# Two-layer trunk: attention, gated short convolution, output projections and per-layer gates

A Trainium2 kernel in raw Bass, and a series of changes to it. Each change is traced through the code, then its result is given.

The kernel carries 512 tokens of width 1024 through two layers: the first attends over eight head pairs, the second runs a gated short convolution, and each is followed by an output projection and a per-layer gate. The tensor engine takes numbered projection steps that alternate between the banks `ps_pj[0]` and `ps_pj[1]`, and the float32 factors of these steps are each split into a rounded part and a remainder. The scalar engine rounds weights and activations, takes the squares, `Exp` and `Tanh`, while the vector engine forms remainders, scales results and updates `xT`, and the GpSimd engine forms further weight remainders. Weights pass through two raw buffers and a ring of four places. All order between engines comes from counted semaphores: `pj_done` and `pj_free` for the banks, `act_ready` for activation tiles, `w_ready` for weights, `acc_done` and `ms_done` for the norm sums.

## The inputs

The reference program's inputs, by name, type and shape:

~~~text
x: float32 [1, 512, 1024]
p: float32 [2, 1, 512, 256]
attn_w_in: float32 [1, 1024, 4112]
attn_b_f: float32 [1, 16]
attn_w_out: float32 [1, 1024, 1024]
conv_w_in: float32 [1, 1024, 4096]
conv_kernel: float32 [1, 3, 1024]
conv_w_out: float32 [1, 1024, 1024]
norm_pre: float32 [2, 1024]
norm_post: float32 [2, 1024]
pe_norm: float32 [2, 1024]
pe_w_gate: float32 [2, 1024, 1024]
pe_w_proj: float32 [2, 256, 1024]
~~~

## The kernel

This version passes the check below. Parts that the changes do not touch are left out, as marked.

~~~python
from contextlib import ExitStack
import numpy as np
import concourse.bass as bass
from concourse import mybir
F32 = mybir.dt.float32
F32R = mybir.dt.float32r
ALU = mybir.AluOpType
ACT = mybir.ActivationFunctionType
P = 128
SEQ = 512
D = 1024
KT = D // P
TT = SEQ // P
HEADS = 16
DH = D // HEADS
PAIRS = HEADS // 2
PLE = 256
PLE_KT = PLE // P
TAPS = 3
EPS = 1e-6
MASKED = -1e30
RING = 4
RAW = 2
LOGIT_BUFS = 4
PT_STEP = (TT - 1) * P
PLE_STEPS = KT // 2
WIDE = 2
STEP_QKVZ = 0
TAIL_STEPS = 2 * (KT - 1) + PLE_STEPS
STEP_OUT = [STEP_QKVZ + 4 * PAIRS, STEP_QKVZ + 4 * PAIRS + TAIL_STEPS + 4 * KT]
STEP_PLE = [s + KT - 1 for s in STEP_OUT]
STEP_GATE = [s + PLE_STEPS for s in STEP_PLE]
STEP_CONV = STEP_OUT[0] + TAIL_STEPS
SLOT_QKVZ = 0
SLOT_OUT = [SLOT_QKVZ + 4 * PAIRS, SLOT_QKVZ + 4 * PAIRS + 6 * KT]
SLOT_GATE = [s + KT for s in SLOT_OUT]
SLOT_CONV = SLOT_GATE[0] + KT
SLOTS = SLOT_GATE[1] + KT
PLE_AFTER = [6, 8]
F_PART = 32
TR_BANKS = 3
SUM_IN_PSUM = 3
USE_V = 0
USE_T = -8
ACT_H = [0, 3 * KT]
ACT_U = [KT, 4 * KT]
ACT_G = [2 * KT, 5 * KT]
SCORE_AT = {0: 0, 1: 1, 2: 2, 3: 3, 6: 4, 7: 5, 8: 6, 9: 7}
TRANSPOSE_AT = {3: 0, 4: 1, 5: 2, 6: 3, 9: 4, 10: 5, 11: 6, 12: 7}
PV_AT = {8: 0, 13: 1}
SUM_AT = {9: 0, 14: 1}
WEIGHTS_AT = 2
V_AT = 14
GROUPS = 16
PLE_COPY_AT = {1: [0], 2: [1], 3: [3]}
PLE_COPY_BEHIND = {2: [2]}
P_AT = 4
NORM_AFTER = KT - 3
SUMS = {1: [0], 3: [2, 1], 5: [4]}
MEANS = {3: 3, 5: 4}
TURN_0_WEIGHTS = {5: [0], 8: [1], 14: [2, 3]}
WARM = 11
LO_TILES = 2
def wait(eng, sem, count):
    if not isinstance(count, int) or count > 0:
        eng.wait_ge(sem, count)
def stream(slot):
    return slot + sum(slot > s + after for s in SLOT_OUT for after in PLE_AFTER)
def ple_stream(l, k):
    return stream(SLOT_OUT[l] + PLE_AFTER[k]) + 1
def tile_step(first, m):
    return first + m - (m > WIDE)
def trunk(nc, xT_in, pT_in, weights, f_in, b_f_in, pre_in, post_in, pe_in, taps_in, outT):
    negc_dram = nc.dram_tensor("negc_scratch", [HEADS, SEQ], F32).ap()
    ctx = ExitStack()
    with ctx:
        def sb(name, shape, dt=F32, at=ctx):
            return at.enter_context(nc.sbuf_tensor(name, shape, dt))
        def sem(name):
            return ctx.enter_context(nc.semaphore(name))
# ... lines 81 to 83 left out
        w_raw = [sb(f"w_raw{i}", [P, KT, P]) for i in range(RAW)]
        w_hi = [sb(f"w_hi{i}", [P, KT, P], F32R) for i in range(RING)]
        w_lo = [sb(f"w_lo{i}", [P, KT, P], F32R) for i in range(RING)]
        ident = sb("ident", [P, P])
        future = sb("future", [P, P])
        mean_f = sb("mean_f", [P, P])
        g_pre = sb("g_pre", [P, 2, KT])
        g_post = sb("g_post", [P, 2, KT])
        g_pe = sb("g_pe", [P, 2, KT])
        taps = sb("taps", [P, TAPS, KT])
        rs = sb("rs", [P, SEQ])
        b_f = sb("b_f", [HEADS, 1])
        gap = sb("gap", [P, LOGIT_BUFS])
# ... lines 97 to 124 left out
        w_ple_hi = sb("w_ple_hi", [P, PLE_KT, D], F32R, late)
        w_ple_lo = sb("w_ple_lo", [P, PLE_KT, D], F32R, late)
        p_in = sb("p_in", [P, PLE_KT, SEQ], at=late)
        p_hi = sb("p_hi", [P, PLE_KT, SEQ], F32R, late)
        p_lo = sb("p_lo", [P, PLE_KT, SEQ], F32R, late)
        rs2 = sb("rs2", [P, SEQ], at=late)
        g_raw = [sb(f"g_raw{i}", [P, SEQ], at=late) for i in range(2)]
        t_a = [sb(f"t_a{i}", [P, SEQ], at=late) for i in range(2)]
        t_b = [sb(f"t_b{i}", [P, SEQ], at=late) for i in range(2)]
        late.close()
        norms.close()
        attn = ExitStack()
        logit = [sb(f"logit{i}", [P, SEQ], at=attn) for i in range(LOGIT_BUFS)]
# ... lines 138 to 150 left out
        ps_pj = [ctx.enter_context(nc.psum_tensor(f"ps_pj{i}", [P, SEQ], F32)) for i in range(2)]
        ps_sc = [ctx.enter_context(nc.psum_tensor(f"ps_sc{i}", [P, SEQ], F32)) for i in range(2)]
        ps_tr = [ctx.enter_context(nc.psum_tensor(f"ps_tr{i}", [P, SEQ], F32)) for i in range(TR_BANKS)]
        ps_o = ctx.enter_context(nc.psum_tensor("ps_o", [P, SEQ], F32))
# ... lines 155 to 199 left out
        u_ready = sem("u_ready")
        p_hi_done = sem("p_hi_done")
        p_ready = sem("p_ready")
        sq_ready = sem("sq_ready")
        acc_done = sem("acc_done")
        ms_done = sem("ms_done")
        ln_done = sem("ln_done")
        rs_ready = sem("rs_ready")
        rs_kept = sem("rs_kept")
        wide_done = sem("wide_done")
        g_scaled = sem("g_scaled")
        x_new = sem("x_new")
        v_self = sem("v_self")
# ... lines 213 to 218 left out
        def count(c, per, m0, jj):
            return c + per * m0 + 2 * per * jj
        def halved(c, per, m0, jj):
            return (c + per * m0) // 2 + per * jj
        def tr_uses(c, m0, jj):
            return c // TR_BANKS + 9 // TR_BANKS * (m0 + 2 * jj)
# ... lines 225 to 231 left out
        def parts(l, m):
            n = 2 if l == 1 and m == KT - 1 else 1
            return [slice(i * SEQ // n, (i + 1) * SEQ // n) for i in range(n)]
# ... lines 235 to 270 left out
            def turn(m):
                load_bias(m, 0)
                load_slot(6 + 4 * m, 6)
                load_slot(7 + 4 * m, 7)
                load_bias(m, 1)
                load_slot(8 + 4 * m, 8)
                load_slot(9 + 4 * m, 9)
# ... lines 278 to 309 left out
            def weight_lo(slot, place):
                pool.wait_ge(w_hi_done, slot + stream(place) - place + 1)
                if place in [slot + 4 for slot in SLOT_GATE]:
                    pool.wait_ge(w_ready, stream(place))
                for k in range(0, KT, LO_TILES):
                    tiles = slice(k, k + LO_TILES)
                    last = nc.gpsimd.tensor_tensor(w_lo[place % RING][:, tiles], w_raw[stream(place) % RAW][:, tiles],
                                                   w_hi[place % RING][:, tiles], ALU.subtract)
                last.then_inc(w_ready, 1)
# ... lines 319 to 323 left out
            def turn(m):
                weight_lo(3 + 4 * m, 3)
                weight_lo(4 + 4 * m, 4)
                mask(m, 0)
                weight_lo(5 + 4 * m, 5)
                weight_lo(6 + 4 * m, 6)
                mask(m, 1)
# ... lines 331 to 356 left out
        def _(act):
            def weight_hi(slot, place):
                position = stream(place)
                act.wait_ge(w_loaded[position % RAW], 16 * (position // RAW + 1) + (16 // RAW) * (slot - place))
                if place >= RING:
                    act.wait_ge(pj_done, last_step(place - RING) + 1 + (slot - place))
                nc.scalar.copy(w_hi[place % RING][:], w_raw[position % RAW][:]).then_inc(w_hi_done, 1)
            def ple_weight_hi(l, k):
                position = ple_stream(l, k)
# ... lines 366 to 368 left out
            def log_exp_tables():
                nc.scalar.preload_act_table_set("natural_log_exp_and_others")
            log_exp_tables()
            act.wait_ge(g_loaded[0], 16)
            for k in range(KT):
# ... lines 374 to 376 left out
                if k == 0:
                    act.wait_ge(f_loaded, 16)
                    nc.scalar.copy(f_w[:, :, 0:F_PART], f_raw[:]).then_inc(f_hi_done, 1)
                nc.scalar.activation(x_sq[k][:], xT[:, k, :], ACT.Square).then_inc(x_sq_act, 1)
            weight_hi(0, 0)
            def norm_scale(n, out, power=-0.5):
                act.wait_ge(ms_done, n + 1)
                nc.scalar.activation(ln_ms[:], ps_o[:], ACT.Ln, bias=EPS).then_inc(ln_done, 1)
                act.wait_ge(ln_done, n + 1)
                nc.scalar.activation(out, ln_ms[:], ACT.Exp, scale=power).then_inc(rs_ready, 1)
            def norm_keep():
                nc.scalar.activation(rs[:], ln_ms[:], ACT.Exp, scale=-0.5).then_inc(rs_kept, 1)
            act.wait_ge(f_done, 1)
            nc.scalar.copy(f_half[:], ps_sc[0][F_PART:F_PART + HEADS, :]).then_inc(f_half_done, 1)
            norm_scale(0, rs[:])
            weight_hi(1, 1)
            act.wait_ge(g_loaded[1], 16)
# ... lines 394 to 401 left out
            def score_exp(u, m0, jj):
                act.wait_ge(logit_ready, count(u + 1 - 8, 8, m0, jj))
                b, n = u % LOGIT_BUFS, (u % TT + 1) * P
                nc.scalar.activation(logit[b][:, 0:n], logit[b][:, 0:n], ACT.Exp, scale=-1.0, bias=nmax[:, b:b + 1],
                                     accum_out=rsum[:, b:b + 1]).then_inc(exp_done, 1)
            def pt_round(u, m0, jj):
                n = USE_T + 9 * m0 + u
                act.wait_ge(tr_done, count(USE_T + u + 1, 9, m0, jj))
                if u % TT == 0:
                    wait(act, pv_done, count(u // TT - 2, 2, m0, jj))
                i = u % TT
                nc.scalar.copy(causal(pt_hi, i), ps_tr[n % TR_BANKS][:, 0:(i + 1) * P].rearrange("p (k c) -> p k c", c=P)
                               ).then_inc(pt_hi_done, 1)
            def head_half(h, m0, jj):
                act.wait_ge(pv_done, count(h - 1, 2, m0, jj))
                wait(act, o_free, count(h + 1 - 4, 2, m0, jj))
                own, other = slice(h * DH, h * DH + DH), slice(DH - h * DH, 2 * DH - h * DH)
                nc.scalar.copy(o_half[own, :], ps_o[other, :]).then_inc(o_half_done, 1)
            def turn(m0, jj, project, attend):
                m = m0 + 2 * jj
                b = m0 % 2
                s = STEP_QKVZ + 4 * m0
                for g in range(GROUPS):
                    if attend and g in TRANSPOSE_AT:
                        pt_round(TRANSPOSE_AT[g], m0, jj)
                    if attend and g in SCORE_AT:
                        score_exp(SCORE_AT[g], m0, jj)
                    if g == 1 and attend:
                        act.wait_ge(pj_free[(s - 1) % 2], halved(STEP_QKVZ - 1, 4, m0, jj) + 1)
                        nc.scalar.activation(z_tanh[:], scaled[1][:], ACT.Tanh, scale=0.5
                                             ).then_inc(z_tanh_done, 1)
                    if g in (4, 5) and project:
                        h = g - 4
                        act.wait_ge(pj_free[s % 2], halved(STEP_QKVZ, 4, m0, jj) + 1)
                        for r in range(2):
                            last = nc.scalar.copy(q_hi[b][h][r * DH:r * DH + DH, :], scaled[0][h * DH:h * DH + DH, :])
                        last.then_inc(q_hi_done, 1)
                    if g == 8 and project:
                        act.wait_ge(pj_free[(s + 1) % 2], halved(STEP_QKVZ + 1, 4, m0, jj) + 1)
                        for h in range(2):
                            own = slice(h * DH, h * DH + DH)
                            last = nc.scalar.copy(k_st[b][h][own, :], scaled[1][own, :])
                        last.then_inc(k_hi_done, 1)
                    if g == WEIGHTS_AT and not project:
                        weight_hi(SLOT_OUT[0] + 3, SLOT_OUT[0] + 3)
                    if g % 4 == WEIGHTS_AT and project and attend:
                        weight_hi(count(3 + g // 4, 4, m0, jj), 3 + 4 * m0 + g // 4)
                    if attend and g in SUM_AT:
                        head_half(SUM_AT[g], m0, jj)
                    if g == V_AT and project:
                        n = USE_V
                        act.wait_ge(tr_done, count(USE_V + 1, 9, m0, jj))
                        wait(act, pv_done, count(0, 2, m0, jj))
                        dst = v_st[:].rearrange("p t (a b c) -> p t a b c", a=2, c=DH)
                        src = ps_tr[n % TR_BANKS][:].rearrange("p (t h c) -> p t h c", h=2, c=DH)
                        for h in range(2):
                            last = nc.scalar.copy(dst[:, :, h, h, :], src[:, :, h, :])
                        last.then_inc(v_hi_done, 1)
                    if not attend:
                        for j in TURN_0_WEIGHTS.get(g, []):
                            weight_hi(3 + j, 3 + j)
                    if attend and g == GROUPS - 1:
                        act.wait_ge(u_ready, m)
                        nc.scalar.copy(act_hi[1][:, bass.ds(m - 1, 1), :], o_u[:].rearrange("p (o c) -> p o c", o=1)
                                       ).then_inc(act_hi_done, 1)
            turn(0, 0, True, False)
            turn(1, 0, True, True)
            with act.Fori(0, (PAIRS - 2) // 2) as jj:
                turn(2, jj, True, True)
                turn(3, jj, True, True)
            turn(PAIRS, 0, False, True)
            def square(n, src):
                if n == 2 * KT:
                    act.wait_ge(g_scaled, WIDE + 1)
                    nc.scalar.activation(ps_wide[:], src, ACT.Square).then_inc(acc_done, 1)
                elif n % KT == 0:
                    act.wait_ge(ms_done, n // KT + 1)
                    nc.scalar.activation(acc[:], src, ACT.Square).then_inc(acc_done, 1)
                else:
                    wait(act, acc_done, n - 1)
                    nc.scalar.activation(sq[n % 2][:], src, ACT.Square).then_inc(sq_ready, 1)
            for l in range(2):
# ... lines 484 to 487 left out
                for m in range(KT):
# ... lines 489 to 492 left out
                    else:
                        act.wait_ge(pj_done, s + 1)
                        bank = ps_pj[s % 2]
                    square(3 * KT * l + m, bank[:])
# ... lines 497 to 505 left out
                    if m == P_AT:
                        act.wait_ge(p_loaded, 16 * l + 16)
                        nc.scalar.copy(p_hi[:], p_in[:]).then_inc(p_hi_done, 1)
                weight_hi(SLOT_GATE[l] + 3, SLOT_GATE[l] + 3)
                norm_scale(3 * l + 1, ps_o[:])
                act.wait_ge(g_loaded[3], 16)
                def ple_copy(m):
                    s = STEP_PLE[l] + m
                    act.wait_ge(pj_done, s + 1)
                    nc.scalar.copy(pleT[:, m, :], ps_pj[s % 2][:]).then_inc(pj_free[s % 2], 1)
                for m in range(KT):
                    act.wait_ge(x_new, 2 * KT * l + m + 1)
                    nc.scalar.activation(a_g[:, m, :], xT[:, m, :], ACT.Copy, scale=g_pe[:, l, m:m + 1]
                                         ).then_inc(act_hi_done, 1)
                    for tile in PLE_COPY_AT.get(m, []):
                        ple_copy(tile)
                    square(3 * KT * l + KT + m, xT[:, m, :])
                    for tile in PLE_COPY_BEHIND.get(m, []):
                        ple_copy(tile)
                def gate_copy(m):
                    wait(act, g_scaled, (WIDE + 1) * l)
                    s = STEP_GATE[l] + m
                    act.wait_ge(pj_done, s + 1)
                    nc.scalar.copy(g_raw[m][:], ps_pj[s % 2][:]).then_inc(pj_free[s % 2], 1)
                def gate_weight(m):
                    if m < KT + 3 * (l == 0):
# ... lines 532 to 537 left out
                def gate_next(m):
                    if l == 0 and m >= 0:
                        act.wait_ge(x_new, KT + m + 1)
                        nc.scalar.activation(a_h[:, m, :], xT[:, m, :], ACT.Copy, scale=g_pre[:, 1, m:m + 1]
                                             ).then_inc(act_hi_done, 1)
                        square(2 * KT + m, xT[:, m, :])
                for m in range(KT):
# ... lines 545 to 547 left out
                    for i, tokens in enumerate(parts(l, m)):
                        if m <= WIDE:
                            act.wait_ge(g_scaled, (WIDE + 1) * l + m + 1)
                        else:
                            s = tile_step(STEP_GATE[l], m) + i
                            act.wait_ge(pj_free[s % 2], s // 2 + 1)
                        nc.scalar.activation(t_b[m % 2][:, tokens], t_a[m % 2][:, tokens], ACT.Tanh, scale=0.5
                                             ).then_inc(g_tanh, 1)
                    gate_next(m - 1)
                    if m > 1:
                        gate_weight(m + 4)
                if l == 0:
                    log_exp_tables()
                gate_next(KT - 1)
                if l == 0:
                    norm_scale(3, rs2[:], -1.0)
                    norm_keep()
                    nc.scalar.preload_act_table(ACT.Tanh)
                    with act.Fori(0, KT) as m:
                        for j in range(4):
                            slot = SLOT_CONV + 3 + j
                            weight_hi(4 * m + slot, slot)
                        sz = STEP_CONV + 3
                        act.wait_ge(pj_free[sz % 2], sz // 2 + 1 + 2 * m)
                        nc.scalar.activation(cv_t[:], cv_z[:], ACT.Tanh, scale=0.5).then_inc(cz_tanh, 1)
                        act.wait_ge(cv_self, 6 * m + 6)
# ... lines 574 to 576 left out
        def _(dve):
            added = 0
            for k in range(KT):
                dve.wait_ge(act_hi_done, k + 1)
                nc.vector.scalar_tensor_tensor(act_lo[0][:, k, :], xT[:, k, :], g_pre[:, 0, k:k + 1],
                                               act_hi[0][:, k, :], ALU.mult, ALU.subtract
                                               ).then_inc(act_ready, 1)
                for other in SUMS.get(k, []):
                    dve.wait_ge(x_sq_act, k + 1)
# ... lines 586 to 599 left out
            def score_logits(u, m0, jj):
                h, i, b, n = u // TT, u % TT, u % LOGIT_BUFS, (u % TT + 1) * P
                dve.wait_ge(sc_done, count(u + 1 - 8, 8, m0, jj))
                if i == 0:
                    dve.wait_ge(bias_ready[h], count(0, 4, m0, jj))
                if u >= LOGIT_BUFS:
                    dve.wait_ge(tr_done, count(USE_T + u - 4 + 1, 9, m0, jj))
                else:
                    wait(dve, tr_done, count(USE_T - 9 + u + 4 + 1, 9, m0, jj))
                nc.vector.memset(gap[:, b:b + 1], 0.0)
                nc.vector.tensor_tensor_reduce(out=logit[b][:, 0:n], in0=ps_sc[u % 2][:, 0:n], in1=bias[h][:, i, 0:n],
                                               scale=-1.0, scalar=3e38, op0=ALU.add, op1=ALU.min,
                                               accum_out=nmax[:, b:b + 1]).then_inc(logit_ready, 1)
            def normalise(u, m0, jj):
                b, n = u % LOGIT_BUFS, (u % TT + 1) * P
                dve.wait_ge(exp_done, count(u + 1 - 8, 8, m0, jj))
                nc.vector.reciprocal(rrec[:, b:b + 1], rsum[:, b:b + 1]).then_inc(rec_done, 1)
                dve.wait_ge(rec_done, count(u + 1 - 8, 8, m0, jj))
                nc.vector.tensor_scalar(logit[b][:, 0:n], logit[b][:, 0:n], rrec[:, b:b + 1], None, ALU.mult
                                        ).then_inc(prob_ready, 1)
            def pt_rest(u, m0, jj):
                n, i = USE_T + 9 * m0 + u, u % TT
                dve.wait_ge(pt_hi_done, count(u + 1 - 8, 8, m0, jj))
                nc.vector.tensor_tensor(causal(pt_lo, i), ps_tr[n % TR_BANKS][:, 0:(i + 1) * P].rearrange("p (k c) -> p k c", c=P),
                                        causal(pt_hi, i), ALU.subtract).then_inc(tr_free[n % TR_BANKS], 1)
# ... lines 625 to 628 left out
            def turn(m0, jj, project, attend):
# ... lines 630 to 632 left out
                def scale(j):
                    bank = (s + j) % 2
                    dve.wait_ge(pj_done, count(STEP_QKVZ + j + 1, 4, m0, jj))
                    nc.vector.scalar_tensor_tensor(scaled[j % 2][:], ps_pj[bank][:], DH ** -0.5 if j == 0 else 1.0,
                                                   rs[:], ALU.mult, ALU.mult).then_inc(pj_free[bank], 1)
                for g in range(GROUPS):
                    if g == 0 and attend:
# ... lines 640 to 645 left out
                        dve.wait_ge(q_lo_done, m + 1)
                        scale(2)
                    if attend and g in SCORE_AT:
                        score_logits(SCORE_AT[g], m0, jj)
                    if attend and g - 1 in SCORE_AT:
                        normalise(SCORE_AT[g - 1], m0, jj)
                    if attend and g in TRANSPOSE_AT:
                        pt_rest(TRANSPOSE_AT[g], m0, jj)
                    if g == 2 and attend:
                        dve.wait_ge(z_tanh_done, m)
                        nc.vector.scalar_tensor_tensor(z_silu[:], z_tanh[:], 1.0, scaled[1][:], ALU.add, ALU.mult)
                    if g in (5, 6) and project:
                        h = g - 5
                        dve.wait_ge(q_hi_done, count(h + 1, 2, m0, jj))
# ... lines 660 to 688 left out
                    if attend and g == GROUPS - 1:
                        dve.wait_ge(act_hi_done, m + KT)
                        tile = bass.ds(m - 1, 1)
                        nc.vector.tensor_tensor(act_lo[1][:, tile, :], o_u[:].rearrange("p (o c) -> p o c", o=1),
                                                act_hi[1][:, tile, :], ALU.subtract).then_inc(act_ready, 1)
            turn(0, 0, True, False)
            turn(1, 0, True, True)
# ... lines 696 to 700 left out
            def add_square(n):
                if n % KT > 0:
                    dve.wait_ge(sq_ready, n - n // KT)
                    dve.wait_ge(acc_done, n)
                    total = ps_wide if n // KT + 1 == SUM_IN_PSUM else acc
                    out = acc if n % KT == KT - 1 else total
                    nc.vector.tensor_tensor(out[:], total[:], sq[n % 2][:], ALU.add).then_inc(acc_done, 1)
            def chain(ins):
                ins.then_inc(v_self, 1)
                chained[0] += 1
                return chained[0]
            for l in range(2):
                a_g, a_h = (act_hi[l], act_lo[l]), (act_hi[1 - l], act_lo[1 - l])
                def weight_lo(position, lo, hi):
                    dve.wait_ge(w_hi_done, position + 1)
                    dve.wait_ge(w_ready, position)
                    raw = w_raw[position % RAW][:].rearrange("p k c -> p (k c)")
                    nc.vector.tensor_tensor(lo, raw, hi, ALU.subtract).then_inc(w_ready, 1)
                def slot_lo(slot):
                    lo, hi = (w[slot % RING][:].rearrange("p k c -> p (k c)") for w in (w_lo, w_hi))
# ... lines 721 to 723 left out
                for m in range(KT):
# ... lines 725 to 730 left out
                    if m == P_AT:
                        dve.wait_ge(p_hi_done, l + 1)
                        nc.vector.tensor_tensor(p_lo[:], p_in[:], p_hi[:], ALU.subtract).then_inc(p_ready, 1)
                slot_lo(SLOT_GATE[l] + 3)
                dve.wait_ge(rs_ready, 3 * l + 2)
                links = {}
                for m in range(-1, KT + 1):
                    if 0 <= m < KT:
                        dve.wait_ge(v_self, links[m])
                        nc.vector.tensor_tensor(xT[:, m, :], xT[:, m, :], t_a[m % 2][:], ALU.add).then_inc(x_new, 1)
                    if m > 0:
                        dve.wait_ge(act_hi_done, ACT_G[l] + m)
                        nc.vector.scalar_tensor_tensor(a_g[1][:, m - 1, :], xT[:, m - 1, :], g_pe[:, l, m - 1:m],
                                                       a_g[0][:, m - 1, :], ALU.mult, ALU.subtract
                                                       ).then_inc(act_ready, 1)
                    if m + 1 < KT:
                        links[m + 1] = chain(nc.vector.tensor_tensor(t_a[(m + 1) % 2][:], yT[:, m + 1, :], ps_o[:],
                                                                     ALU.mult))
                dve.wait_ge(rs_ready, 3 * l + 3)
                def gate_rest(m):
                    if l == 0 and m >= 0:
                        dve.wait_ge(act_hi_done, ACT_H[1] + m + 1)
                        nc.vector.scalar_tensor_tensor(a_h[1][:, m, :], xT[:, m, :], g_pre[:, 1, m:m + 1],
                                                       a_h[0][:, m, :], ALU.mult, ALU.subtract
                                                       ).then_inc(act_ready, 1)
                        add_square(2 * KT + m)
                def gate_scale(m, i=0):
                    if m < WIDE:
                        s = STEP_GATE[l] + m
                        dve.wait_ge(pj_free[s % 2], s // 2 + 1)
                        nc.vector.tensor_tensor(t_a[m][:], g_raw[m][:], ps_o[:], ALU.mult).then_inc(g_scaled, 1)
                    elif m == WIDE:
                        dve.wait_ge(rs_kept, 2 * l + 1)
                        dve.wait_ge(wide_done, 2 * l + 2)
                        nc.vector.tensor_tensor(t_a[m % 2][:], ps_wide[:], rs[:], ALU.mult).then_inc(g_scaled, 1)
                    else:
                        s = tile_step(STEP_GATE[l], m) + i
                        tokens = parts(l, m)[i]
                        dve.wait_ge(pj_done, s + 1)
                        nc.vector.tensor_tensor(t_a[m % 2][:, tokens], ps_pj[s % 2][:, tokens], rs[:, tokens],
                                                ALU.mult).then_inc(pj_free[s % 2], 1)
                gate_scale(0)
                for m in range(KT):
                    whole = len(parts(l, m)) == 1
                    if m == 0:
                        gate_scale(1)
                    elif m > 1 and whole:
                        gate_scale(m)
                    gate_rest(m - 2)
                    ple = pleT[:, m, :] if m < PLE_STEPS else ps_ple[m - PLE_STEPS][:]
                    gated = t_a[m % 2] if m < PLE_STEPS else ps_ple[m - PLE_STEPS]
                    for i, tokens in enumerate(parts(l, m)):
                        if not whole:
# ... lines 784 to 788 left out
                        nc.vector.scalar_tensor_tensor(xT[:, m, tokens], gated[:, tokens], 0.5, xT[:, m, tokens],
                                                       ALU.mult, ALU.add).then_inc(x_new, 1)
                gate_rest(KT - 2)
                gate_rest(KT - 1)
                if l == 1:
                    continue
                nc.vector.memset(cv_w[:, 0:TAPS - 1], 0.0).then_inc(cv_pad, 1)
                dve.wait_ge(rs_ready, 4)
                dve.wait_ge(cv_pad, 1)
                dve.wait_ge(g_loaded[4], 16)
                with dve.Fori(0, KT) as m:
                    s = [STEP_CONV + j for j in range(4)]
                    bank = [ps_pj[i % 2] for i in s]
                    dve.wait_ge(pj_done, 4 * m + s[0] + 1)
                    nc.vector.tensor_tensor(cv_c[:], bank[0][:], rs2[:], ALU.mult).then_inc(pj_free[s[0] % 2], 1)
                    dve.wait_ge(pj_free[s[0] % 2], 2 * m + s[0] // 2 + 1)
                    dve.wait_ge(pj_done, 4 * m + s[1] + 1)
                    nc.vector.tensor_tensor(cv_w[:, TAPS - 1:TAPS - 1 + SEQ], bank[1][:], cv_c[:], ALU.mult
                                            ).then_inc(pj_free[s[1] % 2], 1)
                    dve.wait_ge(pj_free[s[1] % 2], 2 * m + s[1] // 2 + 1)
                    nc.vector.tensor_scalar(cv_y[0][:], cv_w[:, 2:2 + SEQ], taps[:, 2, bass.ds(m, 1)], None, ALU.mult
                                            ).then_inc(cv_self, 1)
# ... lines 811 to 816 left out
                    dve.wait_ge(cv_self, 6 * m + 3)
                    dve.wait_ge(pj_done, 4 * m + s[2] + 1)
                    nc.vector.tensor_tensor(cv_y[1][:], bank[2][:], cv_y[0][:], ALU.mult
                                            ).then_inc(pj_free[s[2] % 2], 1)
# ... lines 821 to 830 left out
                    nc.vector.tensor_tensor(cv_z[:], cv_y[1][:], cv_t[:], ALU.mult).then_inc(cv_self, 1)
                    dve.wait_ge(act_hi_done, m + ACT_U[1] + 1)
                    tile = bass.ds(m, 1)
                    nc.vector.tensor_tensor(act_lo[0][:, tile, :], cv_z[:].rearrange("p (o c) -> p o c", o=1),
                                            act_hi[0][:, tile, :], ALU.subtract).then_inc(act_ready, 1)
        @block.tensor
        def _(pe):
            def products(bank, place, a, ks, first, last, w=None, tokens=slice(0, SEQ)):
                for k in ks:
                    w_h = w_hi[place % RING][:, k, :] if w is None else w[k][0]
                    w_l = w_lo[place % RING][:, k, :] if w is None else w[k][1]
                    out = bank[:, tokens]
                    nc.tensor.matmul(out, w_h, a[0][:, k, tokens], start=k == first, stop=False)
                    nc.tensor.matmul(out, w_h, a[1][:, k, tokens], start=False, stop=False)
                    end = nc.tensor.matmul(out, w_l, a[0][:, k, tokens], start=False, stop=k == last)
                return end
            act0, act1 = (act_hi[0], act_lo[0]), (act_hi[1], act_lo[1])
            def transposes(n, tiles):
                for t, tile in enumerate(tiles):
                    last = nc.tensor.transpose(ps_tr[n % TR_BANKS][:, t * P:(t + 1) * P], tile, ident[:])
                last.then_inc(tr_done, 1)
            def norm_mean(n):
                pe.wait_ge(acc_done, KT * n)
                nc.tensor.matmul(ps_o[:], mean_f[:], acc[:], start=True, stop=True).then_inc(ms_done, 1)
            pe.wait_ge(consts, 3)
            for _ in range(WARM):
                nc.tensor.matmul(ps_tr[1][:, 0:P], mean_f[:], mean_f[:], start=True, stop=True)
            pe.wait_ge(f_ready, 1)
            for k in range(KT):
                pe.wait_ge(act_ready, k + 1)
                nc.tensor.matmul(ps_sc[0][0:2 * F_PART, :], f_w[:, k, :], act_hi[0][:, k, :], start=k == 0, stop=False)
                end = nc.tensor.matmul(ps_sc[0][0:2 * F_PART, :], f_w[:, k, :], act_lo[0][:, k, :], start=False,
                                       stop=k == KT - 1)
                if k == KT - 1:
                    end.then_inc(f_done, 1)
                if k in MEANS:
                    pe.wait_ge(x_sum, MEANS[k])
                elif k >= 6:
                    pe.wait_ge(x_sq_act, k + 1)
                if k in MEANS or k >= 6:
                    end = nc.tensor.matmul(ps_o[:], mean_f[:], x_sq[k][:], start=k == 3, stop=k == KT - 1)
            end.then_inc(ms_done, 1)
            for j in range(2):
                bank, place = ps_pj[(STEP_QKVZ + j) % 2], (SLOT_QKVZ + j) % RING
# ... lines 875 to 879 left out
                for k in range(KT):
                    end = nc.tensor.matmul(bank[:], w_lo[place][:, k, :], act_hi[0][:, k, :], start=False,
                                           stop=k == KT - 1)
                end.then_inc(pj_done, 1)
            def turn(m0, jj, project, attend):
                b = m0 % 2
                for g in range(GROUPS):
                    j = g // 4
                    s = STEP_QKVZ + 4 * m0 + j
                    if attend and g in TRANSPOSE_AT:
                        u = TRANSPOSE_AT[g]
                        pe.wait_ge(prob_ready, count(u + 1 - 8, 8, m0, jj))
                        wait(pe, tr_free[(USE_T + u) % TR_BANKS], tr_uses(USE_T + u, m0, jj))
                        transposes(USE_T + u, [logit[u % LOGIT_BUFS][:, k * P:(k + 1) * P] for k in range(u % TT + 1)])
                    if g == V_AT and project:
                        sv = STEP_QKVZ + 4 * m0 + 2
                        pe.wait_ge(pj_free[sv % 2], halved(STEP_QKVZ + 2, 4, m0, jj) + 1)
                        wait(pe, tr_free[USE_V % TR_BANKS], tr_uses(USE_V, m0, jj))
                        transposes(USE_V, [scaled[0][:, t * P:(t + 1) * P] for t in range(TT)])
                    if attend and g in SCORE_AT:
                        u = SCORE_AT[g]
                        h, i = u // TT, u % TT
                        if g == 0:
                            pe.wait_ge(qk_ready, count(0, 1, m0, jj))
                        if m0 == 1 and g == 0:
                            pe.wait_ge(f_sum, 1)
                        wait(pe, logit_ready, count(u - 8 - 1, 8, m0, jj))
                        queries, keys = slice(i * P, (i + 1) * P), slice(0, (i + 1) * P)
                        nc.tensor.matmul(ps_sc[u % 2][:, keys], q_hi[1 - b][h][:, queries], k_st[1 - b][h][:, keys],
                                         start=True, stop=False)
                        nc.tensor.matmul(ps_sc[u % 2][:, keys], q_lo[1 - b][h][:, queries], k_st[1 - b][h][:, keys],
                                         start=False, stop=True).then_inc(sc_done, 1)
                    if project and (m0 > 0 or j >= 2):
                        if g % 4 == 0:
                            pe.wait_ge(w_ready, count(SLOT_QKVZ + j + 1, 4, m0, jj))
                            wait(pe, pj_free[s % 2], halved(STEP_QKVZ + j, 4, m0, jj))
                        k = 2 * (g % 4)
                        end = products(ps_pj[s % 2], s, act0, [k, k + 1], 0, KT - 1)
                        if g % 4 == 3:
                            end.then_inc(pj_done, 1)
                    elif not project and g < 2 * (KT - 1):
                        j, k = g // (KT - 1), g % (KT - 1)
                        s = STEP_OUT[0] + j
                        if k == 0:
                            pe.wait_ge(w_ready, SLOT_OUT[0] + j + 1)
                            pe.wait_ge(pj_free[s % 2], s // 2)
                        if j == 0:
                            pe.wait_ge(act_ready, ACT_U[0] + k + 1)
                        products(ps_pj[s % 2], SLOT_OUT[0] + j, act1, [k], 0, KT - 1)
                    if attend and g in PV_AT:
                        h = PV_AT[g]
                        n = USE_T + 4 * h + 3
                        pe.wait_ge(tr_free[n % TR_BANKS], tr_uses(n, m0, jj) + 1)
                        wait(pe, o_free, count(h - 2, 2, m0, jj))
                        for k in range(TT):
                            cols = slice(k * PT_STEP + k * P, k * PT_STEP + SEQ)
                            v = v_st[:, k, h * P:(h + 1) * P]
                            nc.tensor.matmul(ps_o[:, k * P:SEQ], v, pt_hi[:, cols], start=k == 0, stop=False)
                            last = nc.tensor.matmul(ps_o[:, k * P:SEQ], v, pt_lo[:, cols], start=False,
                                                    stop=k == TT - 1)
                        last.then_inc(pv_done, 1)
# ... lines 941 to 945 left out
            turn(PAIRS, 0, False, True)
            def weights_ready(slot, more=0):
                pe.wait_ge(w_ready, stream(slot) + 1 + more)
            def step(s, slot, a, tiles, tokens_in_turn=(slice(0, SEQ),), between={}):
                weights_ready(slot)
                for i, tokens in enumerate(tokens_in_turn):
                    bank = (s + i) % 2
                    pe.wait_ge(pj_free[bank], (s + i) // 2)
                    for k in range(KT):
                        if k in between:
                            between[k]()
                        pe.wait_ge(act_ready, tiles + k + 1)
                        end = products(ps_pj[bank], slot, a, [k], 0, KT - 1, tokens=tokens)
                    end.then_inc(pj_done, 1)
            def side_by_side(s, slot, a, tiles, wide=False, between={}, from_k=0):
                for k in range(from_k, KT):
                    pe.wait_ge(act_ready, tiles + k + 1)
                    for j in range(2):
                        if j == 1 and k in between:
                            between[k]()
                        if k == 0:
                            weights_ready(slot + j)
                            pe.wait_ge(pj_free[(s + j) % 2], (s + j) // 2)
                        end = products(ps_pj[(s + j) % 2], slot + j, a, [k], 0, KT - 1)
                        if k == KT - 1:
                            end.then_inc(pj_done, 1)
                    if wide:
                        if k == 0:
                            weights_ready(slot + WIDE)
                        end = products(ps_wide, slot + WIDE, a, [k], 0, KT - 1)
                        if k == KT - 1:
                            end.then_inc(wide_done, 1)
            for l in range(2):
                a_u, a_g = (act1, act0) if l == 0 else (act0, act1)
                if l == 0:
                    weights_ready(SLOT_OUT[l] + WIDE)
                    products(ps_wide, SLOT_OUT[l] + WIDE, a_u, range(KT - 1), 0, KT - 1)
                side_by_side(STEP_OUT[l], SLOT_OUT[l], a_u, ACT_U[l], True, from_k=(KT - 1) * (1 - l))
                for m in range(WIDE + 1, KT):
                    step(tile_step(STEP_OUT[l], m), SLOT_OUT[l] + m, a_u, ACT_U[l])
                pe.wait_ge(p_ready, l + 1)
                pe.wait_ge(w_ready, ple_stream(l, PLE_KT - 1) + 1)
                def ple_tile(bank, m):
                    w = [(w_ple_hi[:, k, m * P:(m + 1) * P], w_ple_lo[:, k, m * P:(m + 1) * P])
                         for k in range(PLE_KT)]
                    for k in range(PLE_KT):
                        if m == NORM_AFTER and k == 1:
                            norm_mean(3 * l + 1)
                        end = products(bank, 0, (p_hi, p_lo), [k], 0, PLE_KT - 1, w)
                    return end
                for m in range(PLE_STEPS, KT):
                    ple_tile(ps_ple[m - PLE_STEPS], m)
                for m in range(PLE_STEPS):
                    s = STEP_PLE[l] + m
                    pe.wait_ge(pj_free[s % 2], s // 2)
                    ple_tile(ps_pj[s % 2], m).then_inc(pj_done, 1)
                side_by_side(STEP_GATE[l], SLOT_GATE[l], a_g, ACT_G[l], True)
                norm_mean(3 * l + 2)
                for m in range(WIDE + 1, KT):
                    step(tile_step(STEP_GATE[l], m), SLOT_GATE[l] + m, a_g, ACT_G[l], parts(l, m))
                if l == 0:
                    side_by_side(STEP_CONV, SLOT_CONV, act1, ACT_H[1],
                                 between={KT - 3: lambda: norm_mean(3)})
                    def conv_steps(m, js):
                        for j in js:
                            s, slot = STEP_CONV + j, SLOT_CONV + j
                            weights_ready(slot, 4 * m)
                            pe.wait_ge(pj_free[s % 2], 2 * m + s // 2)
                            end = products(ps_pj[s % 2], slot, act1, range(KT), 0, KT - 1)
                            end.then_inc(pj_done, 1)
                    conv_steps(0, [2, 3])
                    with pe.Fori(1, KT) as m:
# ... lines 1018 to 1032 left out
def kernel(**inputs):
# ... lines 1034 to 1052 left out
    args = [nc.dram_tensor(name, v.shape, mybir.dt.from_np(v.dtype), kind="ExternalInput").ap()
            for name, v in arrays.items()]
    out = nc.dram_tensor("out_0", (KT, P, SEQ), F32, kind="ExternalOutput").ap()
# ... lines 1056 to 1059 left out
~~~

## The check

Each version is built for the chip and then run in the instruction-level simulator with its race detector on. The run must end, and the outputs must be finite and agree with the reference within bounds. A version can fail by a data race (a PSUM bank conflict among them), a semaphore race, a deadlock, NaN or inf, wrong values, a read of memory that it has not written, or a refusal by the build. The simulator fills memory that was never written with NaN and refuses most reads of bytes that still belong to an earlier tile.

## Change 1, to the kernel above

~~~diff
--- before.py
+++ after.py
@@ -957,18 +957,25 @@
                         pe.wait_ge(act_ready, tiles + k + 1)
                         end = products(ps_pj[bank], slot, a, [k], 0, KT - 1, tokens=tokens)
                     end.then_inc(pj_done, 1)
-            def side_by_side(s, slot, a, tiles, wide=False, between={}, from_k=0):
+            def side_by_side(s, slot, a, tiles, wide=False, between={}, from_k=0, lead=False):
+                def part(k, j):
+                    pe.wait_ge(act_ready, tiles + k + 1)
+                    if j == 1 and k in between:
+                        between[k]()
+                    if k == 0:
+                        weights_ready(slot + j)
+                        pe.wait_ge(pj_free[(s + j) % 2], (s + j) // 2)
+                    end = products(ps_pj[(s + j) % 2], slot + j, a, [k], 0, KT - 1)
+                    if k == KT - 1:
+                        end.then_inc(pj_done, 1)
+                if lead:
+                    part(from_k, 0)
                 for k in range(from_k, KT):
-                    pe.wait_ge(act_ready, tiles + k + 1)
-                    for j in range(2):
-                        if j == 1 and k in between:
-                            between[k]()
-                        if k == 0:
-                            weights_ready(slot + j)
-                            pe.wait_ge(pj_free[(s + j) % 2], (s + j) // 2)
-                        end = products(ps_pj[(s + j) % 2], slot + j, a, [k], 0, KT - 1)
-                        if k == KT - 1:
-                            end.then_inc(pj_done, 1)
+                    if not lead:
+                        part(k, 0)
+                    elif k < KT - 1:
+                        part(k + 1, 0)
+                    part(k, 1)
                     if wide:
                         if k == 0:
                             weights_ready(slot + WIDE)
@@ -980,7 +987,7 @@
                 if l == 0:
                     weights_ready(SLOT_OUT[l] + WIDE)
                     products(ps_wide, SLOT_OUT[l] + WIDE, a_u, range(KT - 1), 0, KT - 1)
-                side_by_side(STEP_OUT[l], SLOT_OUT[l], a_u, ACT_U[l], True, from_k=(KT - 1) * (1 - l))
+                side_by_side(STEP_OUT[l], SLOT_OUT[l], a_u, ACT_U[l], True, from_k=(KT - 1) * (1 - l), lead=l == 1)
                 for m in range(WIDE + 1, KT):
                     step(tile_step(STEP_OUT[l], m), SLOT_OUT[l] + m, a_u, ACT_U[l])
                 pe.wait_ge(p_ready, l + 1)
~~~

`side_by_side` gets a `lead` flag, set for the second layer's output projection, under which the first bank's products for tile `k + 1` are issued before the second bank's for tile `k`. Two things are to be checked: whether every `act_ready` count now awaited earlier is reached without work that the tensor engine has yet to issue, and whether `pj_done` still counts the two steps in order.

The second layer's call has `s` = `STEP_OUT[1]` = 82, `tiles` = `ACT_U[1]` = 32 and `from_k` = 0, so it awaits `act_ready` 33 to 40. The vector engine gives these in its convolution `Fori`, one a trip. Before 34 is awaited, `part(0, 0)` has waited for `pj_free[0]` at 82 // 2 = 41. The 41st release is step 80's, the `cv_y[1]` product of trip 7, so trips 0 to 6 have brought `act_ready` to 39. Trip 7 uses steps 78 to 81, numbered before this call, and the scalar engine's last `weight_hi` there, for slot 82, replaces slot 78, used by step 80. Count 40 needs nothing from step 82 on.

`end.then_inc(pj_done, 1)` fires at `k == KT - 1`. `part(7, 0)` is issued in trip `k` = 6 and `part(7, 1)` in trip 7, and the Trainium skill (TensorE: Matmul & The Clock Gate) states that matmuls complete in program order. Counts 83 and 84 therefore mean steps 82 and 83. The steps accumulate in separate banks, each started once at `k` = 0, so interleaving them disturbs neither sum.

Verdict: it passes the check.

Result: the version passed the check.

## Change 2, on top of change 1

~~~diff
--- before.py
+++ after.py
@@ -87,6 +87,7 @@
         ident = sb("ident", [P, P])
         future = sb("future", [P, P])
         mean_f = sb("mean_f", [P, P])
+        mean_r = sb("mean_r", [P, P], F32R)
         g_pre = sb("g_pre", [P, 2, KT])
         g_post = sb("g_post", [P, 2, KT])
         g_pe = sb("g_pe", [P, 2, KT])
@@ -128,6 +129,8 @@
         p_hi = sb("p_hi", [P, PLE_KT, SEQ], F32R, late)
         p_lo = sb("p_lo", [P, PLE_KT, SEQ], F32R, late)
         rs2 = sb("rs2", [P, SEQ], at=late)
+        acc_hi = sb("acc_hi", [P, SEQ], F32R, late)
+        acc_lo = sb("acc_lo", [P, SEQ], F32R, late)
         g_raw = [sb(f"g_raw{i}", [P, SEQ], at=late) for i in range(2)]
         t_a = [sb(f"t_a{i}", [P, SEQ], at=late) for i in range(2)]
         t_b = [sb(f"t_b{i}", [P, SEQ], at=late) for i in range(2)]
@@ -203,6 +206,9 @@
         sq_ready = sem("sq_ready")
         acc_done = sem("acc_done")
         ms_done = sem("ms_done")
+        mean_rounded = sem("mean_rounded")
+        acc_hi_done = sem("acc_hi_done")
+        acc_lo_done = sem("acc_lo_done")
         ln_done = sem("ln_done")
         rs_ready = sem("rs_ready")
         rs_kept = sem("rs_kept")
@@ -384,6 +390,9 @@
                 nc.scalar.activation(ln_ms[:], ps_o[:], ACT.Ln, bias=EPS).then_inc(ln_done, 1)
                 act.wait_ge(ln_done, n + 1)
                 nc.scalar.activation(out, ln_ms[:], ACT.Exp, scale=power).then_inc(rs_ready, 1)
+            def acc_round(n):
+                act.wait_ge(acc_done, KT * n)
+                nc.scalar.copy(acc_hi[:], acc[:]).then_inc(acc_hi_done, 1)
             def norm_keep():
                 nc.scalar.activation(rs[:], ln_ms[:], ACT.Exp, scale=-0.5).then_inc(rs_kept, 1)
             act.wait_ge(f_done, 1)
@@ -470,6 +479,8 @@
                 turn(2, jj, True, True)
                 turn(3, jj, True, True)
             turn(PAIRS, 0, False, True)
+            act.wait_ge(consts, 3)
+            nc.scalar.copy(mean_r[:], mean_f[:]).then_inc(mean_rounded, 1)
             def square(n, src):
                 if n == 2 * KT:
                     act.wait_ge(g_scaled, WIDE + 1)
@@ -522,6 +533,7 @@
                     square(3 * KT * l + KT + m, xT[:, m, :])
                     for tile in PLE_COPY_BEHIND.get(m, []):
                         ple_copy(tile)
+                acc_round(3 * l + 2)
                 def gate_copy(m):
                     wait(act, g_scaled, (WIDE + 1) * l)
                     s = STEP_GATE[l] + m
@@ -560,6 +572,7 @@
                     log_exp_tables()
                 gate_next(KT - 1)
                 if l == 0:
+                    acc_round(3)
                     norm_scale(3, rs2[:], -1.0)
                     norm_keep()
                     nc.scalar.preload_act_table(ACT.Tanh)
@@ -709,6 +722,9 @@
                 ins.then_inc(v_self, 1)
                 chained[0] += 1
                 return chained[0]
+            def acc_rest(n):
+                dve.wait_ge(acc_hi_done, n)
+                nc.vector.tensor_tensor(acc_lo[:], acc[:], acc_hi[:], ALU.subtract).then_inc(acc_lo_done, 1)
             for l in range(2):
                 a_g, a_h = (act_hi[l], act_lo[l]), (act_hi[1 - l], act_lo[1 - l])
                 def weight_lo(position, lo, hi):
@@ -746,6 +762,7 @@
                     if m + 1 < KT:
                         links[m + 1] = chain(nc.vector.tensor_tensor(t_a[(m + 1) % 2][:], yT[:, m + 1, :], ps_o[:],
                                                                      ALU.mult))
+                acc_rest(2 * l + 1)
                 dve.wait_ge(rs_ready, 3 * l + 3)
                 def gate_rest(m):
                     if l == 0 and m >= 0:
@@ -774,7 +791,11 @@
                     whole = len(parts(l, m)) == 1
                     if m == 0:
                         gate_scale(1)
-                    elif m > 1 and whole:
+                    elif m == WIDE:
+                        gate_scale(m)
+                        dve.wait_ge(x_new, 2 * KT * l + KT + m)
+                        gate_scale(m + 1)
+                    elif m > WIDE + 1 and whole:
                         gate_scale(m)
                     gate_rest(m - 2)
                     ple = pleT[:, m, :] if m < PLE_STEPS else ps_ple[m - PLE_STEPS][:]
@@ -792,6 +813,7 @@
                 gate_rest(KT - 1)
                 if l == 1:
                     continue
+                acc_rest(2)
                 nc.vector.memset(cv_w[:, 0:TAPS - 1], 0.0).then_inc(cv_pad, 1)
                 dve.wait_ge(rs_ready, 4)
                 dve.wait_ge(cv_pad, 1)
@@ -852,6 +874,11 @@
             def norm_mean(n):
                 pe.wait_ge(acc_done, KT * n)
                 nc.tensor.matmul(ps_o[:], mean_f[:], acc[:], start=True, stop=True).then_inc(ms_done, 1)
+            def split_mean(n):
+                pe.wait_ge(mean_rounded, 1)
+                pe.wait_ge(acc_lo_done, n)
+                nc.tensor.matmul(ps_o[:], mean_r[:], acc_hi[:], start=True, stop=False)
+                nc.tensor.matmul(ps_o[:], mean_r[:], acc_lo[:], start=False, stop=True).then_inc(ms_done, 1)
             pe.wait_ge(consts, 3)
             for _ in range(WARM):
                 nc.tensor.matmul(ps_tr[1][:, 0:P], mean_f[:], mean_f[:], start=True, stop=True)
@@ -1007,12 +1034,12 @@
                     pe.wait_ge(pj_free[s % 2], s // 2)
                     ple_tile(ps_pj[s % 2], m).then_inc(pj_done, 1)
                 side_by_side(STEP_GATE[l], SLOT_GATE[l], a_g, ACT_G[l], True)
-                norm_mean(3 * l + 2)
+                split_mean(2 * l + 1)
                 for m in range(WIDE + 1, KT):
                     step(tile_step(STEP_GATE[l], m), SLOT_GATE[l] + m, a_g, ACT_G[l], parts(l, m))
                 if l == 0:
                     side_by_side(STEP_CONV, SLOT_CONV, act1, ACT_H[1],
-                                 between={KT - 3: lambda: norm_mean(3)})
+                                 between={KT - 3: lambda: split_mean(2)}, lead=True)
                     def conv_steps(m, js):
                         for j in js:
                             s, slot = STEP_CONV + j, SLOT_CONV + j
~~~

Three means become two-matmul sums over `mean_r`, `acc_hi` and `acc_lo`, `gate_scale(3)` moves up into gate tile 2, and the convolution's `side_by_side` takes `lead`. Two things are to be checked: whether `t_a[1]` is rewritten only after gate tile 1's last read of it, and whether the `acc_done`, `acc_hi_done` and `acc_lo_done` waits order each split without a cycle between engines.

Gate tile 1 ends with the `scalar_tensor_tensor` that reads `gated`, here `t_a[1]`, and increments `x_new`. A layer's residual adds give eight increments before the gate tiles, so tile 1 brings the count to 10, and to 26 in the second layer. With `m` = 2, `dve.wait_ge(x_new, 2 * KT * l + KT + m)` asks for exactly that, and `gate_scale(3)` writes `t_a[1]` behind it. Its own wait, `pj_done` 46 in the first layer, is for step 45, which needs `pj_free[1]` at 22 from `gate_copy(0)` and nothing from tile 2.

Each `n` raises `acc_done` once, so `acc_round` waits for 16, 24 and 40, with the scalar engine's own squares already issued. `acc_rest` follows `acc_hi_done` 1, 2, 3, and `split_mean` follows `acc_lo_done` 1, 2, 3. Ahead of the second split, `gate_rest(KT - 1)` has brought `act_ready` to 32, while the convolution's `lead` order has asked for 31. Since `ms_done` now follows `acc_lo_done`, `square(24)`, which waits for `ms_done` 4, overwrites `acc` after every reader. Each split runs forward without a circle.

Verdict: it passes the check.

Result: the version passed the check.

## Change 3, on top of change 2

~~~diff
--- before.py
+++ after.py
@@ -793,7 +793,6 @@
                         gate_scale(1)
                     elif m == WIDE:
                         gate_scale(m)
-                        dve.wait_ge(x_new, 2 * KT * l + KT + m)
                         gate_scale(m + 1)
                     elif m > WIDE + 1 and whole:
                         gate_scale(m)
~~~

The vector engine's wait on `x_new` between `gate_scale(2)` and `gate_scale(3)` in gate tile 2 is removed. Two things are to be checked: whether gate tile 1's final read of `t_a[1]` is ordered before `gate_scale(3)` writes that buffer by some remaining wait, and whether the scalar engine's `Tanh` for tile 3 writes `t_b[1]` only after tile 1's read of it.

Gate tile 1 closes with the `scalar_tensor_tensor` that reads `gated`, which is `t_a[1]`, and raises `x_new` to 10 in the first layer. The vector engine's next instructions are `gate_scale(2)` and `gate_scale(3)`, and the latter writes `t_a[3 % 2]`, the same buffer. Their waits are `rs_kept` 1, `wide_done` 2 and `pj_done` 46.

`rs_kept` must arrive before `gate_scale(2)`, and in the lines printed the scalar engine awaits `x_new` 10 only in `gate_next(1)`, after a `Tanh` that needs `gate_scale(2)`; it carries nothing of tile 1. `wide_done` and step 45 need gate weights, `act_ready` up to 24 and `pj_free[1]` at 22, from `gate_copy(0)`. No remaining wait covers the read, so the write of `t_a[1]` races with it. The Trainium skill (VectorE: DVE Perf Modes) reports one intervening vector instruction as enough for the stale reads it measured, but those are reads after a write, not an overwrite after a read as here, so `gate_scale(2)` standing between settles nothing for this pair; the ordering rule of the check is what breaks.

`t_b[1]` holds: in the first layer `gate_next(1)` awaits `x_new` 10, tile 1's last instruction, before tile 3's `Tanh`.

Verdict: it fails with a data race.

Result: the version failed with a data race.

~~~text
RaceCondition: Single-core race (core 0)
WRITE(t_a1) without proper synchronization with prior op READ(t_a1) which is DVE instruction #585, but this WRITE is only synchronized with DVE instructions through #584.
Prior Instruction I-2131 : DVE TensorScalarPtr wait:S[v_self]>=10 out=[dt.float32@xT_set+512:[[4096, 128], [1, 512]]] in=[dt.float32@t_a1_set:[[512, 128], [1, 512]], 0.5, dt.float32@xT_set+512:[[4096, 128], [1, 512]]] op0=AluOpType.mult reverse0=False op1=AluOpType.add reverse1=False apply_transpose=False is_tensor_scalar_addr=False is_scalar_tensor_tensor=True is_tensor_tensor_scan=False negate_second_output=False  update:S[x_new]++1
[cut]
~~~
